# A change to a kernel

A Trainium2 kernel in Tile. Each change is traced through the code before it is run; then its result is given, and at the end why.

## The inputs

From the reference program:

~~~python
D_MODEL = 1024
BATCH = 1
SEQ = 128
DEPTH = 2
DEC_BATCH = 1
DEC_SEQ = 1024
PAST_LEN = 128
GRID_W = 64
POS_BASE = 10000.0
D_MIX = D_MODEL
W_GROUP = D_MIX // 4
N_DIR = 2
M_HEADS = 4
M_HD = W_GROUP // M_HEADS
M_CHUNK = 64
POOL_WINDOWS = (2, 4, 8, 16)
POOL_GC = W_GROUP // len(POOL_WINDOWS)
G_HEADS = 4
G_HD = W_GROUP // G_HEADS
G_CHUNK = 128
S_HEADS = 4
S_HD = W_GROUP // S_HEADS
S_GROUPS = 2
S_STATE = 128
S_CONV = 3
S_CHUNK = 64
D_FF = 2816
FFN_CONV = 3
ALPHA = (2 * DEPTH) ** 0.25
BETA = (8 * DEPTH) ** -0.25
LN_EPS = 1e-5
M_COLS = 4 * W_GROUP + 2 * N_DIR * M_HEADS
P_COLS = W_GROUP
G_COLS = 2 * W_GROUP
S_XBC = W_GROUP + 2 * S_GROUPS * S_STATE
S_COLS = W_GROUP + S_XBC + N_DIR * S_HEADS
D_IN = M_COLS + P_COLS + G_COLS + S_COLS
kernel_name = 'hybrid_mlstm_pool_gmlp_ssd_diffusion_step'
~~~

The reference program's inputs, by name, type and shape:

~~~text
x_prompt: float32 [1, 128, 1024]
x_sample: float32 [1, 1024, 1024]
state_mlstm_c: float32 [1, 2, 2, 4, 64, 64]
state_mlstm_n: float32 [1, 2, 2, 4, 64]
state_mlstm_m: float32 [1, 2, 2, 4]
state_ssd: float32 [1, 2, 2, 4, 64, 128]
c: float32 [1, 1024]
c_ctx: float32 [1024]
w_ada: float32 [2, 1024, 6144]
b_ada: float32 [2, 6144]
w_in: float32 [2, 1024, 2840]
b_igate: float32 [2, 2, 4]
b_fgate: float32 [2, 2, 4]
mlstm_norm_g: float32 [2, 256]
w_pool: float32 [2, 4, 64, 64]
pool_scale: float32 [2, 256]
w_spatial: float32 [2, 4, 128, 128]
b_spatial: float32 [2, 4, 128]
ssd_conv_w: float32 [2, 3, 768]
ssd_conv_b: float32 [2, 768]
ssd_dt_bias: float32 [2, 2, 4]
ssd_a_log: float32 [2, 2, 4]
ssd_d: float32 [2, 4]
ssd_norm_g: float32 [2, 256]
w_out: float32 [2, 1024, 1024]
ln1_g: float32 [2, 1024]
ln1_b: float32 [2, 1024]
ffn_w_up: float32 [2, 1024, 5632]
ffn_conv_w: float32 [2, 3, 5632]
ffn_conv_b: float32 [2, 5632]
ffn_w_down: float32 [2, 2816, 1024]
ln2_g: float32 [2, 1024]
ln2_b: float32 [2, 1024]
~~~

## The kernel

This version passes the check below. Parts that the changes do not touch are left out, as marked.

~~~python
import math
from contextlib import ExitStack
from itertools import chain
import concourse.bass as bass
import concourse.tile as tile
from concourse import mybir
from concourse._compat import with_exitstack
from concourse.masks import make_identity
F32 = mybir.dt.float32
F32R = mybir.dt.float32r
AF = mybir.ActivationFunctionType
ALU = mybir.AluOpType
ADD, SUB, MUL, MAX, MIN, POW = ALU.add, ALU.subtract, ALU.mult, ALU.max, ALU.min, ALU.pow
PS = bass.MemoryType.PSUM
P = 128
D = 1024
NL = 2
KD = D // P
NT = 9
CTX = 8
NCOL = 1160
NTOK = 1152
BLK = 386
HB = 290
HT = 2 * HB
AN = 1154
FF = 2816
NF = FF // P
EPS = 1e-5
WB = 4
ALPHA = (2 * NL) ** 0.25
NEG = -1e30
def hcol(i):
    return 2 + P * i if i < CTX else 1028
TOKP = (
# ... lines 36 to 39 left out
CONVP = (
# ... lines 41 to 45 left out
def kernel_body(ctx: ExitStack, tc: tile.TileContext, a, dump=None, layers=NL):
    nc = tc.nc
    V, S, G, T, Q = nc.vector, nc.scalar, nc.gpsimd, nc.tensor, nc.sync
    cp = ctx.enter_context(tc.tile_pool(name="const", bufs=1))
    hp = ctx.enter_context(tc.tile_pool(name="ht", bufs=1))
    wp = ctx.enter_context(tc.tile_pool(name="w", bufs=1))
    pp = ctx.enter_context(tc.tile_pool(name="psum", bufs=1, space=PS))
    def ps():
        return pp.tile([P, 512], F32, tag="ps", name="ps", bufs=5)
    def pf():
        return pp.tile([P, 512], F32, tag="pf", name="pf", bufs=3)
    def pool(name, side=None):
        return tc.tile_pool(name=name, bufs=1, side=side, reuse_waits="tile")
    pin = tc.keep_in_program_order
    xin = [tc.dram_tile([NTOK, D], F32, name=f"xin{l}") for l in range(layers)]
    xmid = [tc.dram_tile([NTOK, D], F32, name=f"xmid{l}") for l in range(layers)]
    gate_d = [tc.dram_tile([2, 2, D], F32, name=f"gate{l}") for l in range(layers)]
    rb_d = [tc.dram_tile([NT, 2, 2, 4, P], F32, name=f"rb{l}") for l in range(layers)]
    wc_d = [tc.dram_tile([2, 8, NT], F32, name=f"wc{l}") for l in range(layers)]
    ym_d = [tc.dram_tile([NT, P, 256], F32, name=f"ym{l}") for l in range(layers)]
    pl_d = [tc.dram_tile([P, 2, NTOK], F32, name=f"pl{l}") for l in range(layers)]
    gu_d = [tc.dram_tile([P, 2, NTOK], F32, name=f"gu{l}") for l in range(layers)]
    hs_d = [tc.dram_tile([P, KD, NCOL], F32, name=f"hs{l}") for l in range(layers)]
    act_d = [tc.dram_tile([NF, P, AN], F32, name=f"act{l}") for l in range(layers)]
    ident = cp.tile([P, P], F32, name="ident")
    make_identity(nc, ident)
    masks = cp.tile([P, 2, P], F32, name="masks")
    G.memset(masks, 0.0)
    G.affine_select(out=masks[:, 0, :], in_=masks[:, 0, :], compare_op=ALU.is_ge, fill=NEG,
                    base=0, pattern=[[1, P]], channel_multiplier=-1)
    G.affine_select(out=masks[:, 1, :], in_=masks[:, 1, :], compare_op=ALU.is_ge, fill=NEG,
                    base=0, pattern=[[-1, P]], channel_multiplier=1)
    pfac = cp.tile([P, 2, 7], F32, name="pfac")
    for m, rows in enumerate(((2, 4), (8, 16))):
        for hf, w in enumerate(rows):
            for j in range(1, w // 2):
                V.memset(pfac[64 * hf:64 * hf + 64, m, j - 1:j], w / (w - j))
    half = cp.tile([P, 4], F32, name="half")
    V.memset(half, -0.5)
    HH = hp.tile([P, KD, NCOL], F32R, name="HH")
    HL = hp.tile([P, KD, NCOL], F32R, name="HL")
    PADS = ((0, 2), (1026, 1028), (1156, 1160))
    def zero_pads():
        for h in (HH, HL):
            for c0, c1 in PADS:
                G.memset(h[:, :, c0:c1].bitcast(F32), 0.0)
    zero_pads()
    condw = cp.tile([P, 2 * KD + 30], F32, name="condw")
    G.memset(condw, 0.0)
    cond = condw[:, 0:2 * KD].rearrange("p (k c) -> p k c", c=2)
    pin(Q.dma_start(out=cond, in_=a["cond"]))
    S.activation(cond, cond, AF.Silu)
    pairs = cp.tile([P, 2], F32, name="pairs")
    V.tensor_reduce(pairs, ident.rearrange("p (q r) -> p r q", r=32)[:, 0:2, :], mybir.AxisListType.X, ADD)
    small = {}
    def load_small(l):
        small[l] = sp = cp.tile([P, 250], F32, name=f"pc{l}")
        pin(Q.dma_start(out=sp, in_=a["pcol"][l]))
        V.tensor_scalar(sp[:, 202 + 8:202 + 16], sp[:, 202 + 8:202 + 16], 1.0, None, ADD)
        V.tensor_scalar(sp[:, 202 + 32:202 + 40], sp[:, 202 + 32:202 + 40], 1.0, None, ADD)
        V.tensor_scalar(sp[:, 0:24], sp[:, 0:24], 0.5, None, MUL)
    MF = [cp.tile([P, 2, 4, KD], F32, name=f"mf{l}") for l in range(layers)]
    def wprep(src, n=D, pl=None, eng=G, bufs=None, hold=lambda b: b):
        bufs = bufs or (KD - WB if pl else WB)
        hi = (pl or wp).tile([P, D], F32R, tag="wh", name="wh", bufs=bufs)
        lo = (pl or wp).tile([P, D], F32R, tag="wl", name="wl", bufs=bufs)
        raw = wp.tile([P, D], F32, tag="wr", name="wr", bufs=2)[:, :n]
        hold(Q.dma_start(out=raw, in_=src))
        S.activation(hi[:, :n], raw, AF.Copy)
        eng.tensor_tensor(lo[:, :n], raw, hi.bitcast(F32)[:, :n], SUB)
        return hi, lo
    def mm(out, l, r, start, stop):
        T.matmul(out, l, r, start=start, stop=stop)
    def fm(out, w, c0, n, hold=None):
        wh, wl = w
        for k in range(KD):
            xh, xl = HH[:, k, c0:c0 + n], HL[:, k, c0:c0 + n]
            whk, wlk = wh[:, k * P:(k + 1) * P], wl[:, k * P:(k + 1) * P]
            b = T.matmul(out, whk, xh, start=k == 0, stop=False)
            if k == 0 and hold:
                hold(b)
            mm(out, whk, xl, False, False)
            mm(out, wlk, xh, False, k == KD - 1)
    def tm(out, i, slots, n, hold=None):
        c0 = hcol(i)
        for (wh, wl), k0, kn in slots:
            for q in range(kn):
                k = k0 + q
                xh, xl = HH[:, k, c0:c0 + P], HL[:, k, c0:c0 + P]
                b = T.matmul(out, xh, wh[:, q * n:(q + 1) * n], start=k == 0, stop=False)
                if k == 0 and hold:
                    hold(b)
                mm(out, xh, wl[:, q * n:(q + 1) * n], False, False)
                mm(out, xl, wh[:, q * n:(q + 1) * n], False, k == KD - 1)
    def bada(l, s):
        return small[l][:, 202 + 8 * s:202 + 8 * s + 8]
    SECT = {0: 0, 1: 1, 3: 2, 4: 3}
    def ada_pe(l, sects, tiles, row_tile):
        for s in sects:
            for hf in range(2):
# ... lines 146 to 171 left out
                else:
# ... lines 173 to 177 left out
                    Q.dma_start(out=gate_d[l][0 if s == 2 else 1, :, hf * 512:hf * 512 + 512], in_=brow)
    def rstd(out, var, scale=1.0):
        V.tensor_scalar(out, var, scale, EPS, MUL, ADD)
        G.tensor_tensor(out, out, half[:, 0:out.shape[-1]], POW)
    def stats(z, pl, bufs=2, rs=None):
        st = pl.tile([P, 2, 6], F32, tag="st", name="st", bufs=2)
        for h in range(2):
            V.bn_stats(st[:, h, :], z[:, h * 512:(h + 1) * 512])
        mv = pl.tile([P, 2], F32, tag="mv", name="mv", bufs=max(bufs, 3))
        V.bn_aggr(mv, st.rearrange("p a b -> p (a b)"))
        rs = pl.tile([P, 1], F32, tag="rs", name="rs", bufs=bufs) if rs is None else rs
        rstd(rs, mv[:, 1:2])
        nm = pl.tile([P, 1], F32, tag="nm", name="nm", bufs=bufs)
        V.tensor_scalar(nm, mv[:, 0:1], rs, -1.0, MUL, MUL)
        return rs, nm, mv[:, 0:1]
    def stats_s(z, pl):
        junk = pl.tile([P, D], F32, tag="junk", name="junk")
        sums = pl.tile([P, 2], F32, tag="mv", name="sums", bufs=3)
        S.activation(junk, z, AF.Copy, accum_out=sums[:, 0:1])
        V.tensor_scalar(sums[:, 0:1], sums[:, 0:1], -1.0 / D, None, MUL)
        S.activation(junk, z, AF.Square, bias=sums[:, 0:1], accum_out=sums[:, 1:2])
        rs = pl.tile([P, 1], F32, tag="rs", name="rs", bufs=2)
        rstd(rs, sums[:, 1:2], 1.0 / D)
        nm = pl.tile([P, 1], F32, tag="nm", name="nm", bufs=2)
        V.tensor_tensor(nm, sums[:, 0:1], rs, MUL)
        return rs, nm, sums[:, 0:1]
    def norm(out, z, rn):
        S.activation(out, z, AF.Identity, bias=rn[1], scale=rn[0])
    def to_ht(l, which, i, xh, pl, psf=None, both=False, dve=False, spill=None, hold=lambda b: b, eng=G):
# ... lines 207 to 209 left out
        for h in range(2):
            ks = slice(4 * h, 4 * h + 4)
            hf = pl.tile([P, 4, P], F32, tag="hf", name="hf", bufs=4 if both else 2)
# ... lines 213 to 229 left out
            eng.tensor_tensor(HL[:, ks, c0:c0 + P], hf, HH.bitcast(F32)[:, ks, c0:c0 + P], SUB)
    def load_ta(l, hold=lambda b: b):
        return [(wprep(a["wta"][l, :, k0 * 280:(k0 + kn) * 280], kn * 280, eng=V, hold=hold), k0, kn)
                for k0, kn in ((0, 3), (3, 3), (6, 2))]
    def view(t, shape):
        n = 1
        for s in shape[1:]:
            n *= s
        v = t[:, 0:n]
        ax = "abcd"[0:len(shape) - 1]
        if len(ax) > 1:
            v = v.rearrange(f"p ({' '.join(ax)}) -> p {' '.join(ax)}", **dict(zip(ax[1:], shape[2:])))
        return v
    def halves(t):
        return [t[:, 0:512], t[:, 512:D]]
    def open_layer(l):
        es = ExitStack()
        pl = es.enter_context(pool("gates", side="right"))
        rp = pl.tile([P, 548], F32, name="rp")
        pin(Q.dma_start(out=rp, in_=a["prow"][l].partition_broadcast(P)))
        bigs = lambda n: lambda shape, name: view(pl.tile([P, 2368], F32, tag=f"big{n}", name=name), shape)
        VX = bigs(0)([P, NT, 4, 65], "vx")
        V.memset(VX[:, :, :, 64:65], 1.0)
        GT = pl.tile([P, NT, 24], F32, name="gt")
        return es, rp, bigs, VX, GT
    def ta_tile(i, ta, rp, VX, GT, psf):
        p = psf()
        tm(p[:, 0:280], i, ta, 280)
        S.activation(VX[:, i, :, 0:64], p[:, 0:256].rearrange("p (h e) -> p h e", e=64), AF.Copy)
        V.tensor_tensor(GT[:, i, :], p[:, 256:280], rp[:, 0:24], ADD)
    lays, wqs = {}, {}
    dev = cp.tile([P, NT], F32, name="dev")
    with ExitStack() as es:
        lp = es.enter_context(pool("entry"))
        posr = lp.tile([16, 512], F32, name="posr")
        sel = lp.tile([16, D], F32, name="sel")
        posc = lp.tile([P, 512], F32, name="posc")
        pin(Q.dma_start(out=posr, in_=a["posr"]))
        pin(Q.dma_start(out=sel, in_=a["sel"]))
# ... lines 269 to 271 left out
        def enter(i):
            x = lp.tile([P, D], F32, tag="x", name="x", bufs=NT)
            pin(Q.dma_start(out=x, in_=a["x_sample"][i * P:(i + 1) * P, :] if i < CTX else a["x_prompt"]))
            if i < CTX:
                p = pf()
                T.matmul(p, sel[:, i * P:(i + 1) * P], posr, start=True, stop=True)
                G.tensor_tensor(x[:, 512:D], x[:, 512:D], posc, ADD)
                V.tensor_tensor(x[:, 0:512], x[:, 0:512], p, ADD)
            norm(x, x, stats(x, lp, rs=dev[:, i:i + 1]))
            xs.append(x)
        def section(s, hf):
            off = s * D + hf * 512
            p = ps()
            for k in range(0, KD, 2):
                raw = lp.tile([P, 2, 512], F32, tag="wa", name="wa", bufs=4)
# ... lines 287 to 291 left out
            rows = lp.tile([P, 2, 512], F32, tag="wa", name="wa", bufs=4)[:, 0]
# ... lines 293 to 298 left out
        def modulate(k):
            for i, n in ((0, 4), (4, 4), (8, 1)):
# ... lines 301 to 305 left out
                hf = lp.tile([P, 512], F32, tag="hf", name="hf", bufs=4)[:, 0:n * P]
# ... lines 307 to 313 left out
        def q_step(k):
            (wh, wl), ks = wqs[0][0], slice(k * P, (k + 1) * P)
            for j, p in enumerate(qb):
                c = slice(BLK * j, BLK * (j + 1))
                for n, (w, x) in enumerate(((wh, HH), (wh, HL), (wl, HH))):
                    mm(p[:, 0:BLK], w[:, ks], x[:, k, c], k + n == 0, k == KD - 1 and n == 2)
# ... lines 320 to 351 left out
        V.tensor_scalar(dev, dev, ALPHA, None, MUL)
        for l in range(1, layers):
            load_small(l)
    def layer(l):
        sp = small[l]
        for c0, c1 in PADS:
            pin(Q.dma_start(out=hs_d[l][:, :, c0:c1], in_=HH.bitcast(F32)[:, :, c0:c1]))
        es, rp, bigs, VX, GT = lays[l]
        mp = es.enter_context(pool("mix"))
        def big(slot, shape, name):
            if slot < 2:
                return bigs(slot)(shape, name)
            return view(mp.tile([P, 2368], F32, tag=f"big{slot}", name=name), shape)
        V.tensor_scalar(rp[:, 36:548], rp[:, 36:548], 0.5, None, MUL)
        S.activation(rp[:, 28:36], rp[:, 28:36], AF.Exp)
        V.tensor_scalar(rp[:, 28:36], rp[:, 28:36], -1.0, None, MUL)
        ng_m, ng_s, dsk, A8 = rp[:, 36:292], rp[:, 292:548], rp[:, 24:28], rp[:, 28:36]
        def ada_tile(q):
            if q % 2:
                return mp.tile([P, 1, 512], F32, tag="wa", name="wa", bufs=2)[:, 0]
            return mp.tile([P, 512], F32, tag="th", name="wa", bufs=2)
        ada = ada_pe(l, (2, 3, 4), ada_tile, lambda: ada_tile(1))
        def tick(n):
            for _ in range(n):
                next(ada, None)
        y = GT[:, :, 8:24]
        DT = mp.tile([P, NT, 16], F32, name="dt")
        GC = mp.tile([P, NT, 4, 2, 8], F32, name="gc")
        gx = big(4, [P, 10, 144], "gx")
        gs = gx[:, 5:10]
        gv = [gs[:, n, :].rearrange("p (a b) -> p a b", b=16) for n in range(5)]
        V.scalar_tensor_tensor(gv[0], y, -1.0, y, MUL, MAX)
        S.activation(gs[:, 0, :], gs[:, 0, :], AF.Exp, scale=-1.0)
        V.tensor_scalar(gs[:, 1, :], gs[:, 0, :], 2.0, None, ADD)
        V.reciprocal(gs[:, 1, :], gs[:, 1, :])
        z, z2, q = gs[:, 0, :], gs[:, 1, :], gs[:, 2, :]
        V.tensor_tensor(z, z, gs[:, 1, :], MUL)
        V.tensor_tensor(z2, z, z, MUL)
        V.tensor_scalar(q, z2, 1.0 / 17, None, MUL)
        for n in (15, 13, 11, 9, 7, 5, 3):
            V.scalar_tensor_tensor(q, q, 1.0 / n, z2, ADD, MUL)
        V.scalar_tensor_tensor(q, q, 1.0, z, ADD, MUL)
        V.tensor_scalar(gv[3], y, 0.0, None, MAX)
        V.tensor_scalar(gv[4], y, 0.0, None, MIN)
        V.scalar_tensor_tensor(DT, gv[2], 2.0, gv[3], MUL, ADD)
        XX = gx[:, 0:5].rearrange("p a b -> p (a b)").rearrange("p (a i c) -> p a i c", a=2, c=40)
        X1, X2 = XX[:, 0], XX[:, 1]
        G.memset(XX, 0.0)
        for d in range(2):
            o = 32 * d
            V.scalar_tensor_tensor(X1[:, :, o:o + 4], gv[2][:, :, 4 * d:4 * d + 4], -2.0,
                                   gv[4][:, :, 4 * d:4 * d + 4], MUL, ADD)
            V.tensor_tensor(X1[:, :, o + 4:o + 8], DT[:, :, 8 + 4 * d:12 + 4 * d],
                            A8[:, 4 * d:4 * d + 4].unsqueeze(1).to_broadcast([P, NT, 4]), MUL)
            V.tensor_copy(X2[:, :, o:o + 4], GT[:, :, 4 * d:4 * d + 4])
        R1 = big(3, [P, 2, NTOK], "r1")
        R2 = big(4, [P, 2, NTOK], "r2")
        R3 = big(5, [P, 2, NTOK], "r3")
        LFR, IGR, BR, MR, RR, RM = R1[:, 0, :], R1[:, 1, :], R2[:, 0, :], R2[:, 1, :], R3[:, 0, :], R3[:, 1, :]
        for x, r in ((X1, LFR), (X2, IGR)):
            for i0 in (0, 4, 8):
                p = ps()
                n = min(4, NT - i0)
                for i in range(i0, i0 + n):
                    T.transpose(p[0:40, (i - i0) * P:(i - i0 + 1) * P], x[:, i, :], ident)
                S.activation(r[0:40, i0 * P:(i0 + n) * P], p[0:40, 0:n * P], AF.Copy)
        G.memset(R2[0:40], 0.0)
        G.memset(RM[0:40], 1.0)
        RMv = RM.rearrange("p (i t) -> p i t", t=P)
        G.memset(RMv[0:8, :, 0:1], 0.0)
        G.memset(RMv[32:40, :, P - 1:P], 0.0)
        MM = mp.tile([40, 3, NT + 1], F32, tag="min", name="min_")
        MIN_, RL, WCR, MO = MM[:, 0, 0:NT], MM[:, 1, 0:NT], MM[:, 2, 0:NT], MM[:, 0:2, NT]
        G.memset(MM, 0.0)
        Q.dma_start(out=MIN_[0:4, 0:1], in_=a["sm_m"][l, 0])
        Q.dma_start(out=MIN_[32:36, 7:8], in_=a["sm_m"][l, 1])
        V.tensor_tensor_scan(BR[0:8, :], RM[0:8, :], LFR[0:8, :], 0.0, MUL, ADD)
        V.tensor_tensor_scan(BR[32:40, ::-1], RM[32:40, ::-1], LFR[32:40, ::-1], 0.0, MUL, ADD)
        V.tensor_tensor_scan(MR[0:4, 0:1024], LFR[0:4, 0:1024], IGR[0:4, 0:1024], MIN_[0:4, 0:1], ADD, MAX)
        V.tensor_tensor_scan(MR[32:36, 0:1024][:, ::-1], LFR[32:36, 0:1024][:, ::-1], IGR[32:36, 0:1024][:, ::-1],
                             MIN_[32:36, 7:8], ADD, MAX)
        V.tensor_tensor_scan(MR[0:4, 1024:NTOK], LFR[0:4, 1024:NTOK], IGR[0:4, 1024:NTOK], 0.0, ADD, MAX)
        V.tensor_tensor_scan(MR[32:36, 1024:NTOK][:, ::-1], LFR[32:36, 1024:NTOK][:, ::-1],
                             IGR[32:36, 1024:NTOK][:, ::-1], 0.0, ADD, MAX)
        tv = lambda r: r.rearrange("p (i t) -> p i t", t=P)
        V.tensor_copy(MIN_[0:4, 1:8], tv(MR)[0:4, 0:7, P - 1])
        V.tensor_copy(MIN_[32:36, 0:7], tv(MR)[32:36, 1:8, 0])
        V.tensor_tensor(RR[0:40], BR[0:40], MR[0:40], SUB)
        for ty in range(2):
            for d in range(2):
                o = 32 * d + 4 * ty
                Q.dma_start(out=rb_d[l][:, ty, d].rearrange("i h t -> h i t"), in_=tv(RR)[o:o + 4])
        V.tensor_copy(RL[0:8, :], tv(RR)[0:8, :, P - 1])
        V.tensor_copy(RL[32:40, :], tv(RR)[32:40, :, 0])
        V.tensor_tensor(IGR[0:40], IGR[0:40], BR[0:40], SUB)
        V.tensor_tensor(tv(LFR)[0:40], tv(RR)[0:40], MIN_.unsqueeze(2).to_broadcast([40, NT, P]), ADD)
        V.tensor_tensor(tv(BR)[0:40], tv(IGR)[0:40], RL.unsqueeze(2).to_broadcast([40, NT, P]), ADD)
        V.tensor_copy(MO[0:4, 0:1], MR[0:4, NTOK - 1:NTOK])
        V.tensor_copy(MO[32:36, 1:2], MR[32:36, 1024:1025])
        Q.dma_start(out=a["o_m"][l, 0], in_=MO[0:4, 0:1])
        Q.dma_start(out=a["o_m"][l, 1], in_=MO[32:36, 1:2])
        S.activation(LFR[0:40], LFR[0:40], AF.Exp)
        S.activation(BR[0:40], BR[0:40], AF.Exp)
        S.activation(MR[0:40], MR[0:40], AF.Exp, scale=-1.0)
        V.tensor_tensor(WCR, RL, MIN_, ADD)
        S.activation(WCR, WCR, AF.Exp)
        for d in range(2):
            Q.dma_start(out=wc_d[l][d], in_=WCR[32 * d:32 * d + 8, :])
        WCM = mp.tile([P, 2, 2, NT], F32, name="wcm")
        WCS = mp.tile([P, 2, 4, NT], F32, name="wcs")
        for d in range(2):
            for par in range(2):
                Q.dma_start(out=WCM[64 * par:64 * par + 64, d],
                            in_=wc_d[l][d, 0:4].rearrange("(a b) i -> b a i", b=2)[par].partition_broadcast(64))
            Q.dma_start(out=WCS[:, d], in_=wc_d[l][d, 4:8].partition_broadcast(P))
        for i0 in range(0, NT, 3):
            p = ps()
            for i in range(i0, i0 + 3):
                for n, r in enumerate((IGR, LFR, BR, MR)):
                    o = ((i - i0) * 4 + n) * 40
                    T.transpose(p[:, o:o + 40], r[0:40, i * P:(i + 1) * P], ident[0:40, 0:40])
            pv = p[:, 0:480].rearrange("p (n c) -> p n c", c=40)
            gcv = GC[:, i0:i0 + 3].rearrange("p i q d h -> p (i q) d h")
            V.tensor_copy(gcv[:, :, 0, :], pv[:, :, 0:8])
            V.tensor_copy(gcv[:, :, 1, :], pv[:, :, 32:40])
        if dump is not None:
            dump("gc", GC.rearrange("p a b c d -> p (a b c d)"))
            dump("dt", DT.rearrange("p a b -> p (a b)"))
        def fm_block(w, j, pieces, dst, scale=1.0):
            p = pf()
            fm(p[:, 0:BLK], w, BLK * j, BLK)
            for c0, c1, t0 in pieces:
                S.activation(dst[:, t0:t0 + c1 - c0], p[:, c0:c1], AF.Copy, scale=scale)
            tick(1)
        QT, KT = big(1, [P, 2, NTOK], "qt") if l else QT0, big(2, [P, 2, NTOK], "kt")
# ... lines 487 to 495 left out
        def tok(i):
            return slice(i * P, (i + 1) * P)
        def bc(ap, shape):
            return ap.to_broadcast(shape)
        def decay(i, ty, d):
            e = mp.tile([P, 4, P], F32, tag="e", name="e", bufs=3)
            Q.dma_start(out=e, in_=rb_d[l][i, ty, d].partition_broadcast(P))
            G.tensor_tensor(e, e, masks[:, d].unsqueeze(1).to_broadcast([P, 4, P]), ADD)
            for h in range(4):
                S.activation(e[:, h, :], e[:, h, :], AF.Exp, bias=GC[:, i, 0, d, 4 * ty + h:4 * ty + h + 1])
            return e
        def mlstm_a(MS):
            Q.dma_start(out=MS[:, 0, :, 0, :], in_=a["sm_c"][l, :, :, 0, :])
            Q.dma_start(out=MS[:, 7, :, 1, :], in_=a["sm_c"][l, :, :, 1, :])
            for i in range(NT):
                p = ps()
                for m in range(2):
                    T.transpose(p[:, m * P:(m + 1) * P], KT[:, m, tok(i)], ident)
                kt = mp.tile([P, 256], F32, tag="kt", name="kt", bufs=3)
                S.activation(kt, p[:, 0:256], AF.Copy)
                vw = mp.tile([P, 2, 4, 65], F32, tag="t2", name="vw", bufs=2)
                for d in range(2):
                    G.tensor_tensor(vw[:, d], VX[:, i],
                                    GC[:, i, 2, d, 0:4].unsqueeze(2).to_broadcast([P, 4, 65]), MUL)
                u = ps()
                uv = u[:, 0:260].rearrange("p (a d e) -> p a d e", a=2, d=2)
                for h in range(4):
                    o = 64 * (h % 2)
                    T.matmul(uv[o:o + 64, h // 2], kt[:, h * 64:(h + 1) * 64], vw[:, :, h, :], start=True, stop=True)
                if i == CTX:
                    co = mp.tile([P, 260], F32, tag="hn", name="co")
                    S.activation(co, u[:, 0:260], AF.Copy)
                    Q.dma_start(out=a["o_c"][l], in_=co)
                    yield
# ... lines 530 to 542 left out
        def mlstm_b(MS, i):
# ... lines 544 to 548 left out
            ns = mp.tile([P, 2, 4, 65], F32, tag="t2", name="ns", bufs=2)
# ... lines 550 to 575 left out
            rd = mp.tile([P, 2, 4], F32, tag="rd", name="rd", bufs=2)
# ... lines 577 to 579 left out
            hn = mp.tile([P, 2, 4, 64], F32, tag="hn", name="hn")
            G.tensor_tensor(hn, ns[:, :, :, 0:64], rd.unsqueeze(3).to_broadcast([P, 2, 4, 64]), MUL)
            hs = mp.tile([P, 256], F32, tag="hs", name="hs", bufs=2)
            V.tensor_tensor(hs, hn[:, 0].rearrange("p a b -> p (a b)"), hn[:, 1].rearrange("p a b -> p (a b)"), ADD)
            st = mp.tile([P, 4, 6], F32, tag="hst", name="hst", bufs=2)
            mv = mp.tile([P, 4, 2], F32, tag="hmv", name="hmv", bufs=2)
# ... lines 586 to 589 left out
            rs = mp.tile([P, 4], F32, tag="hrs", name="hrs", bufs=2)
# ... lines 591 to 612 left out
        def pooling():
            PL = big(4, [P, 2, 1176], "pl")
# ... lines 615 to 626 left out
            PB = big(5, [P, 2, N0], "pb")
# ... lines 628 to 650 left out
        def pool_mix():
            wpl = mp.tile([P, 2, P], F32, tag="wpl", name="wpl")
            Q.dma_start(out=wpl, in_=a["w_pool"][l])
            (PL, PB), = pooled
            for m in range(2):
                for s0, n, t0 in ((8, 512, 0), (520, 512, 512), (1040, P, 1024)):
                    p = pf()
                    T.matmul(p[:, 0:n], wpl[:, m, :], PL[:, m, s0:s0 + n], start=True, stop=True)
                    S.activation(PB[:, m, t0:t0 + n], p[:, 0:n], AF.Copy, scale=sp[:, 24 + m:25 + m])
                Q.dma_start(out=pl_d[l][:, m, :], in_=PB[:, m, 0:NTOK])
            yield
        def gmlp_u():
            for m in range(2):
                w = wprep(a["wfm"][l, 12 + m])
                for j, pieces in TOKP:
                    p = pf()
                    fm(p[:, 0:BLK], w, BLK * j, BLK)
                    g = mp.tile([P, BLK], F32, tag="t2", name="gu", bufs=2)
                    S.activation(g, p[:, 0:BLK], AF.Copy)
                    for c0, c1, t0 in pieces:
                        Q.dma_start(out=gu_d[l][:, m, t0:t0 + c1 - c0], in_=g[:, c0:c1])
                    yield
        def gmlp_v():
            wsp = mp.tile([P, 4, P], F32, name="wsp")
            Q.dma_start(out=wsp, in_=a["w_sp"][l])
            bsp = mp.tile([P, 2, P], F32, tag="wpl", name="bsp")
# ... lines 677 to 681 left out
            for i in range(NT + 1):
                if i < NT:
                    p = pf()
                    tm(p[:, 0:256], i, tg, 256)
                    st = mp.tile([P, 6], F32, tag="gst", name="gst", bufs=2)
                    mv = mp.tile([P, 2], F32, tag="gmv", name="gmv", bufs=2)
                    rs = mp.tile([P, 1], F32, tag="grs", name="grs", bufs=2)
# ... lines 689 to 691 left out
                    vn = mp.tile([P, 256], F32, tag="hs", name="vn", bufs=2)
                    V.tensor_scalar(vn, p[:, 0:256], mv[:, 0:1], rs, SUB, MUL)
                if prev is not None:
                    gu = mp.tile([P, 2, P], F32, tag="kt", name="gut", bufs=3)
# ... lines 696 to 701 left out
                    b = mp.tile([P, 2, P], F32, tag="kt", name="gb", bufs=3)
# ... lines 703 to 708 left out
        def run(g, n=1):
            for _ in range(n):
                next(g, None)
        def conv_bx():
            BT, XS = big(5, [P, 2, NTOK], "bt"), big(4, [P, 2, NTOK], "xs")
            ssd_in.extend((BT, XS))
            for m in range(2):
                yield from fm_conv(6 + m, 2 + m, BT[:, m, :])
            for m in range(2):
                yield from fm_conv(4 + m, m, XS[:, m, :])
# ... lines 719 to 721 left out
        MS = big(3, [P, 8, 2, 2, 65], "ms")
# ... lines 723 to 735 left out
        BT, XS = ssd_in
        CT = big(2, [P, 2, NTOK], "ct")
        WSD = mp.tile([P, NT, 2, 4], F32, name="wsd")
        DTS = DT[:, :, 8:16].rearrange("p i (d h) -> p i d h", d=2)
        V.tensor_tensor(WSD, GC[:, :, 2, :, 4:8], DTS, MUL)
        XT = big(3, [P, NT, 256], "xt")
        SS = [big(0, [P, 8, 256], "sf"), big(1, [P, 8, 256], "sb")]
        for d in range(2):
            Q.dma_start(out=SS[d][:, 7 * d, :], in_=a["s_ssd"][l, d])
        def ssd_s(i, bt, xw):
# ... lines 746 to 750 left out
            if i == CTX:
                so = mp.tile([P, 512], F32, tag="hn", name="so")
# ... lines 753 to 759 left out
        def ssd_a():
            prev = None
            for i in range(NT + 1):
                if i < NT:
# ... lines 764 to 767 left out
                    bt = mp.tile([P, 256], F32, tag="kt", name="btk", bufs=3)
                    S.activation(bt, p[:, 0:256], AF.Copy)
                    S.activation(XT[:, i, :], p[:, 256:512], AF.Copy)
                    xw = mp.tile([P, 2, 4, 64], F32, tag="t2", name="xw", bufs=2)
# ... lines 772 to 777 left out
            for i in range(7):
                for d, cur, nxt in ((0, i, i + 1), (1, 7 - i, 6 - i)):
                    t = mp.tile([P, 4, 64], F32, tag="hs", name="sst", bufs=2)
# ... lines 781 to 783 left out
        def pair(i):
            return YP[:, i % 4]
# ... lines 786 to 798 left out
        def ssd_y(i, e):
# ... lines 800 to 807 left out
            if i < CTX:
# ... lines 809 to 813 left out
                yi = mp.tile([P, 2, 4, 64], F32, tag="hn", name="yi")
# ... lines 815 to 818 left out
        def load_gates():
            return [(wprep(a["wto"][l, :, s * D:(s + 1) * D]), 2 * s, 2) for s in range(4)]
        def gate_mm(i, to):
            p = pf()
            tm(p, i, to, 512, pin)
            return p
        def gate_a(i, p):
            ym = pair(i)[:, 0]
            th = (mp.tile([P, 1, 512], F32, tag="wa", name="th", bufs=2)[:, 0] if i % 2 else
                  mp.tile([P, 512], F32, tag="th", name="th", bufs=2))
            Q.dma_start(out=ym, in_=ym_d[l][i])
            S.activation(th, p, AF.Tanh, scale=0.5)
            V.scalar_tensor_tensor(ym, th[:, 0:256], 1.0, ym, ADD, MUL)
            zz = th[:, 256:512]
            V.scalar_tensor_tensor(zz, zz, 1.0, p[:, 256:512], ADD, MUL)
            return zz
        def load_pg(i):
            pg = [mp.tile([P, 2, P], F32, tag=t, name="pg", bufs=n) for t, n in (("kt", 3), ("hs", 2))]
            Q.dma_start(out=pg[0], in_=pl_d[l][:, :, tok(i)])
            Q.dma_start(out=pg[1], in_=gu_d[l][:, :, tok(i)])
            return pg
        def gate_b(i, zz, pg):
# ... lines 841 to 843 left out
            ssq = mp.tile([P, 2], F32, tag="ssq", name="ssq", bufs=2)
# ... lines 845 to 847 left out
            rs = mp.tile([P, 2], F32, tag="srs", name="srs", bufs=2)
# ... lines 849 to 876 left out
        YP = big(4, [P, 4, 2, 256], "yp")
# ... lines 878 to 894 left out
        def row(pl, tag, src, bufs=1):
            t = pl.tile([P, D], F32, tag=tag, name=tag, bufs=bufs)
            Q.dma_start(out=t, in_=src.partition_broadcast(P))
            return t
# ... lines 899 to 904 left out
        def project(tiles):
            ps_ = [[ps(), ps()] for _ in tiles]
            for k in range(KD):
                for i, p in zip(tiles, ps_):
                    c0 = hcol(i)
                    (wh, wl), xh, xl = wo[k], HH[:, k, c0:c0 + P], HL[:, k, c0:c0 + P]
                    for x, w in ((xh, wh), (xh, wl), (xl, wh)):
                        for h in range(2):
                            mm(p[h], x, w[:, h * 512:(h + 1) * 512], k == 0 and w is wh and x is xh, k == KD - 1 and x is xl)
            return ps_
        def residual(i, p):
            g1 = g1l if i < CTX else g1c
            z = op.tile([P, D], F32, tag="z", name="z", bufs=3)
            x = op.tile([P, D], F32, tag="x", name="x", bufs=3)
            Q.dma_start(out=x, in_=xin[l][i * P:(i + 1) * P, :])
            for h in range(2):
                V.tensor_tensor(z[:, h * 512:(h + 1) * 512], p[h], g1[:, h * 512:(h + 1) * 512], MUL)
            V.scalar_tensor_tensor(z, x, ALPHA if l else dev[:, i:i + 1], z, MUL, ADD)
            return z, x, stats(z, op)
        def affine(i, z, x, rn):
            norm(x, z, rn)
            V.tensor_tensor(x, x, lng, MUL)
            (V if i >= 7 else G).tensor_tensor(x, x, lnb, ADD)
            Q.dma_start(out=xmid[l][i * P:(i + 1) * P, :], in_=x)
        NP = 2
        w0, u0 = {}, {}
        def row_tile(name="row"):
            return up_.tile([P, NCOL], F32, tag="row", name=name, bufs=6)
        def plain(f, j, hold=lambda b: b):
            if f not in w0:
                w0[f] = [wprep(a["wup"][l, f + NF * part], eng=V) for part in range(2)]
                u0[f] = row_tile("ug"), row_tile("uv")
            for part in range(2):
                p = pf()
                fm(p[:, 0:HB], w0[f][part], HB * j, HB)
                hold(S.activation(u0[f][part][:, HB * j:HB * (j + 1)], p[:, 0:HB], AF.Copy))
# ... lines 941 to 969 left out
        def hi_lo(hi, lo, src, eng=V):
            S.activation(hi, src, AF.Copy)
            eng.tensor_tensor(lo, src, hi.bitcast(F32), SUB)
        def tbuf(n, dt=F32R):
            return (up_ if n < 4 else tpl).tile([P, 2, HB], dt, tag=f"t{n}", name="tc", bufs=1)
        def sum_tile():
            return up_.tile([P, D], F32, tag="sw", name="sw")
        TC = {}
# ... lines 978 to 1005 left out
        def cw(f, part):
            m = f + NF * part
            return sp[:, 26 + 4 * m:30 + 4 * m]
# ... lines 1009 to 1024 left out
        def pieces(f, out):
            rg, rv = (wp.tile([P, D], F32, tag="wr", name="wr", bufs=2) for _ in range(2))
# ... lines 1027 to 1030 left out
            def put(src):
                n = len(out)
                if n % 2 == 0:
                    slots.append([wp.tile([P, D], F32R, tag=t, name=t, bufs=WB) for t in ("wh", "wl")])
                hi, lo = (x[:, h0 if n % 2 == 0 else h1] for x in slots[-1])
                hi_lo(hi, lo, src)
                out.append((hi, lo))
# ... lines 1038 to 1055 left out
        def product(out, w, xh, xl, first):
            wh, wl = w
            for k in range(4):
                ks = slice(k * P, (k + 1) * P)
                for n, (x, y) in enumerate(((wh, xh), (wh, xl), (wl, xh))):
                    T.matmul(out, x[:, ks], y[k], start=first and k + n == 0, stop=k == 3 and n == 2,
                             skip_group_check=not first)
        def seven(f, w, ug, uv):
            A, B, C, E = {}, {}, {}, {}
# ... lines 1065 to 1070 left out
            for n, (bank, x, first) in enumerate(steps):
# ... lines 1072 to 1075 left out
                for b in range(2):
                    o1, o2 = slice(HB * b, HB * (b + 1)), slice(HT + HB * b, HT + HB * (b + 1))
                    q = bank[b]
                    if n == 0:
                        s1[b] = up_.tile([P, HB], F32, tag="s1", name="s1", bufs=2)
                        S.activation(s1[b], q, AF.Copy)
                    elif n == 1:
                        s2[b] = up_.tile([P, HB], F32, tag="s2", name="s2", bufs=2)
# ... lines 1084 to 1120 left out
        def act_split(f, r):
            hi, lo = (x[:, f % 8, :] for x in (HH, HL))
            hi_lo(hi[:, 2:2 + AN], lo[:, 2:2 + AN], r, G if f % 2 else V)
            return hi, lo
        def wdn(f, pl=None):
            return wprep(a["wdn"][l, f * P:(f + 1) * P, :], pl=pl, eng=G if f % 2 else V, bufs=3 if pl else WB)
        def ahead():
            def load(f):
                rows.append(row_tile("ar")[:, 0:AN])
                Q.dma_start(out=rows[-1], in_=act_d[l][f])
# ... lines 1131 to 1166 left out
        ACC = cpool.tile([P, NT, D], F32, name="acc")
        rp = tes.enter_context(pool("ada"))
        def act_load(f):
            r = ap.tile([P, AN], F32, tag="row", name="ar", bufs=3)
            Q.dma_start(out=r, in_=act_d[l][f])
            return act_split(f, r)
        def down(fs_, acts, ws, i, mode, p=None, last=True):
            c0 = hcol(i)
            more, p = p is not None, p or [ps(), ps()]
# ... lines 1176 to 1192 left out
        def wide():
            return rp.tile([P, D], F32, tag="wa", name="wa", bufs=3)
        twin = []
        def ada_tile(q):
            if q % 2 == 0:
                twin[:] = halves(wide())
            return twin[q % 2]
# ... lines 1200 to 1202 left out
        def stage(gi):
            if gi < len(groups):
                pl = w2 if gi % 2 else None
                loaded[gi] = [act_load(f) for f in groups[gi]], [wdn(f, pl) for f in groups[gi]]
        for gi, fl in enumerate(groups):
# ... lines 1208 to 1216 left out
            if gi == len(groups) - 3:
# ... lines 1218 to 1220 left out
                for i in range(NT):
                    down(fl, at, ws, i, "add")
                    if i in (0, CTX):
                        g2 = rp.tile([P, D], F32, tag="g2", name="g2")
# ... lines 1225 to 1241 left out
            for i in range(NT + 3):
# ... lines 1243 to 1254 left out
                if 1 <= i <= NT:
                    g2 = g2l if i < NT else g2c
                    o = ACC[:, i - 1, :]
                    for h in range(2):
                        hs = slice(h * 512, (h + 1) * 512)
                        z = tp.tile([P, 512], F32, tag="zr", name="zr", bufs=2)
# ... lines 1261 to 1288 left out
def _layouts(x):
    import numpy as np
    L = NL
# ... lines 1292 to 1330 left out
    def enc(n):
        ang = np.arange(n, dtype=np.float32)[:, None] * fr[None, :]
        return np.concatenate([np.sin(ang), np.cos(ang)], -1).astype(np.float32)
# ... lines 1334 to 1336 left out
_OUTS = {
# ... lines 1338 to 1343 left out
def kernel(**inputs):
# ... lines 1345 to 1349 left out
    for name, v in _layouts(inputs).items():
        arrays[f"in_{name}"] = v
        args[name] = nc.dram_tensor(f"in_{name}", v.shape, mybir.dt.from_np(v.dtype), kind="ExternalInput").ap()
    for name, shape in _OUTS.items():
        args[name] = nc.dram_tensor(f"out_{name}", shape, F32, kind="ExternalOutput").ap()
# ... lines 1355 to 1358 left out
    L = NL
# ... lines 1360 to 1370 left out
~~~

## The check

Each version is built for the chip and then run in the instruction-level simulator with its race detector on. The run must end, and the outputs must be finite and agree with the reference within bounds. A version can fail by a data race, a semaphore race, a deadlock, NaN or inf, wrong values, a read of memory that it has not written, or a refusal by the build. The simulator fills memory that was never written with NaN and refuses most reads of bytes that still belong to an earlier tile. Tile gives a tile its slot at its first write; tiles of one tag take their slots in the order in which the code first writes them, while other ready work may be reordered; a deadlock over slots is found when the kernel is built. The race detector takes semaphore waits and drains, with what follows from them, as order. Queue order serves between TensorE's matmuls and transposes, except in the row-tile case below; on another engine it does not order a compute instruction's write after an earlier compute instruction's read, whatever the distance. It also counts as data races, when nothing orders them, two engines on one PSUM bank and 32-partition quadrant, reads included; two matmuls from different row tiles of one tiling mode into one bank and quadrant; and two Pool instructions in which different Q7 cores both read or both write the same 16 partitions, the cores being counted from each operand's start partition. A wait on an engine's compute instruction covers its earlier compute instructions. Most reads of SBUF or PSUM bytes last written under another tensor's name are refused, padding included.

## Change 1, to the kernel above

~~~diff
--- before.py
+++ after.py
@@ -60,8 +60,7 @@
     xin = [tc.dram_tile([NTOK, D], F32, name=f"xin{l}") for l in range(layers)]
     xmid = [tc.dram_tile([NTOK, D], F32, name=f"xmid{l}") for l in range(layers)]
     gate_d = [tc.dram_tile([2, 2, D], F32, name=f"gate{l}") for l in range(layers)]
-    rb_d = [tc.dram_tile([NT, 2, 2, 4, P], F32, name=f"rb{l}") for l in range(layers)]
-    wc_d = [tc.dram_tile([2, 8, NT], F32, name=f"wc{l}") for l in range(layers)]
+    rb_d = [tc.dram_tile([2, NT, 2, 4, P], F32, name=f"rb{l}") for l in range(layers)]
     ym_d = [tc.dram_tile([NT, P, 256], F32, name=f"ym{l}") for l in range(layers)]
     pl_d = [tc.dram_tile([P, 2, NTOK], F32, name=f"pl{l}") for l in range(layers)]
     gu_d = [tc.dram_tile([P, 2, NTOK], F32, name=f"gu{l}") for l in range(layers)]
@@ -377,8 +376,24 @@
         y = GT[:, :, 8:24]
         DT = mp.tile([P, NT, 16], F32, name="dt")
         GC = mp.tile([P, NT, 4, 2, 8], F32, name="gc")
-        gx = big(4, [P, 10, 144], "gx")
-        gs = gx[:, 5:10]
+        gx = big(4, [P, 2368], "gx")
+        gs = gx[:, 720:1440].rearrange("p (n c) -> p n c", c=144)
+        XF = gx[:, 0:288]
+        XX = XF.rearrange("p (x d i h) -> p x d i h", x=2, d=2, h=8)
+        NR = 8 * NT
+        ones, selT, mrow, sel8 = gx[:, 1440:1568], gx[0:40, 1568:1640], gx[0:NR, 1640:1649], gx[0:NR, 1656:1664]
+        neg, zc = gx[0:NR, 1664:1665], gx[0:NR, 1665:1666]
+        G.memset(ones, 1.0)
+        G.memset(zc, 0.0)
+        G.memset(selT, 0.0)
+        G.memset(XX[:, 1, :, :, 4:8], 0.0)
+        for o in (0, 32):
+            V.tensor_copy(selT[o:o + 8].rearrange("p (i h) -> p i h", h=8),
+                          ident[o:o + 8, o:o + 8].unsqueeze(1).to_broadcast([8, NT, 8]))
+        V.tensor_reduce(mrow, ident[0:NR, 0:NR].rearrange("p (i h) -> p i h", h=8), mybir.AxisListType.X, ADD)
+        V.tensor_reduce(sel8, ident[0:NR, 0:NR].rearrange("p (i h) -> p h i", h=8), mybir.AxisListType.X, ADD)
+        V.tensor_reduce(neg, sel8[:, 0:4], mybir.AxisListType.X, ADD)
+        V.tensor_scalar(neg, neg, -1.0, None, MUL)
         gv = [gs[:, n, :].rearrange("p (a b) -> p a b", b=16) for n in range(5)]
         V.scalar_tensor_tensor(gv[0], y, -1.0, y, MUL, MAX)
         S.activation(gs[:, 0, :], gs[:, 0, :], AF.Exp, scale=-1.0)
@@ -394,86 +409,77 @@
         V.tensor_scalar(gv[3], y, 0.0, None, MAX)
         V.tensor_scalar(gv[4], y, 0.0, None, MIN)
         V.scalar_tensor_tensor(DT, gv[2], 2.0, gv[3], MUL, ADD)
-        XX = gx[:, 0:5].rearrange("p a b -> p (a b)").rearrange("p (a i c) -> p a i c", a=2, c=40)
-        X1, X2 = XX[:, 0], XX[:, 1]
-        G.memset(XX, 0.0)
         for d in range(2):
-            o = 32 * d
-            V.scalar_tensor_tensor(X1[:, :, o:o + 4], gv[2][:, :, 4 * d:4 * d + 4], -2.0,
+            V.scalar_tensor_tensor(XX[:, 0, d, :, 0:4], gv[2][:, :, 4 * d:4 * d + 4], -2.0,
                                    gv[4][:, :, 4 * d:4 * d + 4], MUL, ADD)
-            V.tensor_tensor(X1[:, :, o + 4:o + 8], DT[:, :, 8 + 4 * d:12 + 4 * d],
+            V.tensor_tensor(XX[:, 0, d, :, 4:8], DT[:, :, 8 + 4 * d:12 + 4 * d],
                             A8[:, 4 * d:4 * d + 4].unsqueeze(1).to_broadcast([P, NT, 4]), MUL)
-            V.tensor_copy(X2[:, :, o:o + 4], GT[:, :, 4 * d:4 * d + 4])
-        R1 = big(3, [P, 2, NTOK], "r1")
-        R2 = big(4, [P, 2, NTOK], "r2")
-        R3 = big(5, [P, 2, NTOK], "r3")
-        LFR, IGR, BR, MR, RR, RM = R1[:, 0, :], R1[:, 1, :], R2[:, 0, :], R2[:, 1, :], R3[:, 0, :], R3[:, 1, :]
-        for x, r in ((X1, LFR), (X2, IGR)):
-            for i0 in (0, 4, 8):
-                p = ps()
-                n = min(4, NT - i0)
-                for i in range(i0, i0 + n):
-                    T.transpose(p[0:40, (i - i0) * P:(i - i0 + 1) * P], x[:, i, :], ident)
-                S.activation(r[0:40, i0 * P:(i0 + n) * P], p[0:40, 0:n * P], AF.Copy)
-        G.memset(R2[0:40], 0.0)
-        G.memset(RM[0:40], 1.0)
-        RMv = RM.rearrange("p (i t) -> p i t", t=P)
-        G.memset(RMv[0:8, :, 0:1], 0.0)
-        G.memset(RMv[32:40, :, P - 1:P], 0.0)
-        MM = mp.tile([40, 3, NT + 1], F32, tag="min", name="min_")
-        MIN_, RL, WCR, MO = MM[:, 0, 0:NT], MM[:, 1, 0:NT], MM[:, 2, 0:NT], MM[:, 0:2, NT]
+            V.tensor_copy(XX[:, 1, d, :, 0:4], GT[:, :, 4 * d:4 * d + 4])
+        RT = big(3, [P, 9, 256], "r")[0:NR]
+        two = lambda n: RT[:, n, :].rearrange("p (d t) -> p d t", d=2)
+        LF, IG, MX, RR, E1, E2, E3 = [two(n) for n in (0, 1, 4, 5, 6, 7, 8)]
+        BM = RT[:, 2:4, :].rearrange("p d (q t) -> p d q t", q=2)
+        p = ps()
+        for n in range(4):
+            T.transpose(p[0:NR, n * P:(n + 1) * P], XF[:, n * NR:(n + 1) * NR], ident)
+        S.activation(RT[:, 0:2].rearrange("p a t -> p (a t)"), p[0:NR], AF.Copy)
+        MM = mp.tile([P, 3, NT], F32, tag="min", name="min_")
+        M8, mn, wc, junk = MM[0:40, 0:2], MM[0:NR, 2, 0:2], MM[0:NR, 2, 2:4], gx[0:NR, 1920:1920 + NT]
         G.memset(MM, 0.0)
-        Q.dma_start(out=MIN_[0:4, 0:1], in_=a["sm_m"][l, 0])
-        Q.dma_start(out=MIN_[32:36, 7:8], in_=a["sm_m"][l, 1])
-        V.tensor_tensor_scan(BR[0:8, :], RM[0:8, :], LFR[0:8, :], 0.0, MUL, ADD)
-        V.tensor_tensor_scan(BR[32:40, ::-1], RM[32:40, ::-1], LFR[32:40, ::-1], 0.0, MUL, ADD)
-        V.tensor_tensor_scan(MR[0:4, 0:1024], LFR[0:4, 0:1024], IGR[0:4, 0:1024], MIN_[0:4, 0:1], ADD, MAX)
-        V.tensor_tensor_scan(MR[32:36, 0:1024][:, ::-1], LFR[32:36, 0:1024][:, ::-1], IGR[32:36, 0:1024][:, ::-1],
-                             MIN_[32:36, 7:8], ADD, MAX)
-        V.tensor_tensor_scan(MR[0:4, 1024:NTOK], LFR[0:4, 1024:NTOK], IGR[0:4, 1024:NTOK], 0.0, ADD, MAX)
-        V.tensor_tensor_scan(MR[32:36, 1024:NTOK][:, ::-1], LFR[32:36, 1024:NTOK][:, ::-1],
-                             IGR[32:36, 1024:NTOK][:, ::-1], 0.0, ADD, MAX)
-        tv = lambda r: r.rearrange("p (i t) -> p i t", t=P)
-        V.tensor_copy(MIN_[0:4, 1:8], tv(MR)[0:4, 0:7, P - 1])
-        V.tensor_copy(MIN_[32:36, 0:7], tv(MR)[32:36, 1:8, 0])
-        V.tensor_tensor(RR[0:40], BR[0:40], MR[0:40], SUB)
-        for ty in range(2):
-            for d in range(2):
-                o = 32 * d + 4 * ty
-                Q.dma_start(out=rb_d[l][:, ty, d].rearrange("i h t -> h i t"), in_=tv(RR)[o:o + 4])
-        V.tensor_copy(RL[0:8, :], tv(RR)[0:8, :, P - 1])
-        V.tensor_copy(RL[32:40, :], tv(RR)[32:40, :, 0])
-        V.tensor_tensor(IGR[0:40], IGR[0:40], BR[0:40], SUB)
-        V.tensor_tensor(tv(LFR)[0:40], tv(RR)[0:40], MIN_.unsqueeze(2).to_broadcast([40, NT, P]), ADD)
-        V.tensor_tensor(tv(BR)[0:40], tv(IGR)[0:40], RL.unsqueeze(2).to_broadcast([40, NT, P]), ADD)
-        V.tensor_copy(MO[0:4, 0:1], MR[0:4, NTOK - 1:NTOK])
-        V.tensor_copy(MO[32:36, 1:2], MR[32:36, 1024:1025])
-        Q.dma_start(out=a["o_m"][l, 0], in_=MO[0:4, 0:1])
-        Q.dma_start(out=a["o_m"][l, 1], in_=MO[32:36, 1:2])
-        S.activation(LFR[0:40], LFR[0:40], AF.Exp)
-        S.activation(BR[0:40], BR[0:40], AF.Exp)
-        S.activation(MR[0:40], MR[0:40], AF.Exp, scale=-1.0)
-        V.tensor_tensor(WCR, RL, MIN_, ADD)
-        S.activation(WCR, WCR, AF.Exp)
+        Q.dma_start(out=M8[0:4, 0, 0:1], in_=a["sm_m"][l, 0])
+        Q.dma_start(out=M8[32:36, 1, 7:8], in_=a["sm_m"][l, 1])
+        last = (P - 1, 0)
+        rev = (lambda x: x, lambda x: x[:, ::-1])
         for d in range(2):
-            Q.dma_start(out=wc_d[l][d], in_=WCR[32 * d:32 * d + 8, :])
+            V.tensor_tensor_scan(rev[d](BM[:, d, 0]), rev[d](LF[:, d]), zc.to_broadcast([NR, P]), 0.0, ADD, ADD)
+            V.tensor_tensor_scan(rev[d](BM[:, d, 1]), rev[d](LF[:, d]), rev[d](IG[:, d]), NEG, ADD, MAX)
+        DQ = gx[0:NR, 1700:1736].rearrange("p (d q i) -> p d q i", d=2, q=2)
+        p = ps()
+        for d in range(2):
+            V.tensor_tensor(DQ[:, d], mrow.unsqueeze(1).to_broadcast([NR, 2, NT]),
+                            BM[:, d, :, last[d]].unsqueeze(2).to_broadcast([NR, 2, NT]), MUL)
+            T.matmul(p[32 * d:32 * d + 8, 0:2 * NT], sel8, DQ[:, d].rearrange("p q i -> p (q i)"), start=True, stop=True)
+        BT8 = gx[0:40, 1900:1900 + NT]
+        for o in (0, 32):
+            V.tensor_copy(BT8[o:o + 4], p[o:o + 4, 0:NT])
+        V.tensor_tensor_scan(M8[0:4, 0, 1:8], BT8[0:4, 0:7], p[0:4, NT:NT + 7], M8[0:4, 0, 0:1], ADD, MAX)
+        V.tensor_tensor_scan(M8[32:36, 1, 0:7][:, ::-1], BT8[32:36, 1:8][:, ::-1], p[32:36, NT + 1:NT + 8][:, ::-1],
+                             M8[32:36, 1, 7:8], ADD, MAX)
+        p = ps()
+        T.matmul(p[0:NR, 0:2 * NT], selT, M8.rearrange("p d i -> p (d i)"), start=True, stop=True)
+        for d in range(2):
+            V.scalar_tensor_tensor(junk, p[0:NR, d * NT:(d + 1) * NT], 1.0, mrow, MUL, MUL, accum_out=mn[:, d:d + 1])
+            V.scalar_tensor_tensor(MX[:, d], BM[:, d, 0], mn[:, d:d + 1], BM[:, d, 1], ADD, MAX)
+        V.scalar_tensor_tensor(RR, MX, neg, BM[:, :, 0], MUL, ADD)
+        for d in range(2):
+            Q.dma_start(out=rb_d[l][d].rearrange("i y h t -> (i y h) t"), in_=RR[:, d])
+            Q.dma_start(out=a["o_m"][l, d], in_=MX[64:68, d, last[d]:last[d] + 1])
+        V.tensor_tensor(IG, IG, BM[:, :, 0], SUB)
+        for d in range(2):
+            rl = RR[:, d, last[d]:last[d] + 1]
+            S.activation(E1[:, d], RR[:, d], AF.Exp, bias=mn[:, d:d + 1])
+            S.activation(E2[:, d], IG[:, d], AF.Exp, bias=rl)
+            V.tensor_tensor(wc[:, d:d + 1], rl, mn[:, d:d + 1], ADD)
+        S.activation(E3, MX, AF.Exp, scale=neg)
+        S.activation(wc, wc, AF.Exp)
+        for d in range(2):
+            p = ps()
+            for n, r in enumerate((IG, E1, E2, E3)):
+                T.transpose(p[:, n * NR:(n + 1) * NR], r[:, d], ident[0:NR, 0:NR])
+            V.tensor_copy(GC[:, :, :, d, :].rearrange("p i q h -> p q i h"),
+                          p[:, 0:4 * NR].rearrange("p (q i h) -> p q i h", q=4, h=8))
         WCM = mp.tile([P, 2, 2, NT], F32, name="wcm")
         WCS = mp.tile([P, 2, 4, NT], F32, name="wcs")
+        WD = gx[0:NR, 1740:1884].rearrange("p (d c) -> p d c", d=2)
+        p = ps()
         for d in range(2):
-            for par in range(2):
-                Q.dma_start(out=WCM[64 * par:64 * par + 64, d],
-                            in_=wc_d[l][d, 0:4].rearrange("(a b) i -> b a i", b=2)[par].partition_broadcast(64))
-            Q.dma_start(out=WCS[:, d], in_=wc_d[l][d, 4:8].partition_broadcast(P))
-        for i0 in range(0, NT, 3):
-            p = ps()
-            for i in range(i0, i0 + 3):
-                for n, r in enumerate((IGR, LFR, BR, MR)):
-                    o = ((i - i0) * 4 + n) * 40
-                    T.transpose(p[:, o:o + 40], r[0:40, i * P:(i + 1) * P], ident[0:40, 0:40])
-            pv = p[:, 0:480].rearrange("p (n c) -> p n c", c=40)
-            gcv = GC[:, i0:i0 + 3].rearrange("p i q d h -> p (i q) d h")
-            V.tensor_copy(gcv[:, :, 0, :], pv[:, :, 0:8])
-            V.tensor_copy(gcv[:, :, 1, :], pv[:, :, 32:40])
+            V.tensor_scalar(WD[:, d], ident[0:NR, 0:NR], wc[:, d:d + 1], None, MUL)
+            T.matmul(p[:, d * NR:(d + 1) * NR], ones[0:NR], WD[:, d], start=True, stop=True)
+        pv = p[:, 0:2 * NR].rearrange("p (d i h) -> p d h i", d=2, h=8)
+        for par in range(2):
+            o = slice(64 * par, 64 * par + 64)
+            V.tensor_copy(WCM[o], pv[o, :, par:4:2])
+        V.tensor_copy(WCS, pv[:, :, 4:8])
         if dump is not None:
             dump("gc", GC.rearrange("p a b c d -> p (a b c d)"))
             dump("dt", DT.rearrange("p a b -> p (a b)"))
@@ -499,7 +505,7 @@
             return ap.to_broadcast(shape)
         def decay(i, ty, d):
             e = mp.tile([P, 4, P], F32, tag="e", name="e", bufs=3)
-            Q.dma_start(out=e, in_=rb_d[l][i, ty, d].partition_broadcast(P))
+            Q.dma_start(out=e, in_=rb_d[l][d, i, ty].partition_broadcast(P))
             G.tensor_tensor(e, e, masks[:, d].unsqueeze(1).to_broadcast([P, 4, P]), ADD)
             for h in range(4):
                 S.activation(e[:, h, :], e[:, h, :], AF.Exp, bias=GC[:, i, 0, d, 4 * ty + h:4 * ty + h + 1])
~~~

### Trace

1. The hunks, in order.
- `rb_d` becomes `[2, NT, 2, 4, P]`, direction first, and `wc_d` is dropped.
- `gx` becomes the flat big4 slot, 2368 columns. New sub-ranges: XF 0:288, gs 720:1440, ones 1440:1568, selT 1568:1640, mrow 1640:1649, sel8 1656:1664, neg 1664, zc 1665, DQ 1700:1736, WD 1740:1884, BT8 1900:1909, junk 1920:1929.
- R1, R2 and R3 (big3, big4, big5) become one `RT` in big3, 72 partitions of (chunk, head).
- `MM` (tag min) becomes `[P, 3, NT]`. `M8`, `mn` and `wc` are views of it.
- Row scans become per-chunk scans, a chunk-level scan over 7 columns, two selector matmuls and a max.
- GC comes from 72-row transposes; WCM and WCS come from a ones matmul instead of DRAM.
- `decay` reads `rb_d[l][d, i, ty]`.

2. Space and overlap. gx ranges in column order end at 288, 1440, 1568, 1640, 1649, 1664, 1665, 1666, 1736, 1884, 1909, 1929; none overlap and all stay under 2368. RT needs 9*256 = 2304 of 2368. MM takes 27 words against 30. Nothing grows.

3. Do the selectors hold what the matmuls need? `ident[0:NR, 0:NR]` viewed (i h) and reduced over h gives mrow[(i,h), i'] = 1 where i' = i. Viewed "h i" and reduced over i it gives sel8, 1 where the head matches. `neg` sums sel8 columns 0:4, then is multiplied by -1: -1 on heads 0..3, 0 on heads 4..7. selT is zeroed on 40 partitions, then rows 0:8 and 32:40 receive the 8x8 identity nine times. Rows 8..31 are zero, not unwritten. Both copies have input and output starting in the same quadrant.

4. Who writes XF before the transposes? Index (x, d, i, h): x=0 heads 0:4 by the first scalar_tensor_tensor, x=0 heads 4:8 by the A8 product, x=1 heads 0:4 from GT, x=1 heads 4:8 by `G.memset(XX[:, 1, :, :, 4:8], 0.0)`. All 288 columns are covered. Transpose n reads columns 72n..72n+71, that is (x,d) = (0,0), (0,1), (1,0), (1,1). `p[0:NR]` then has all 512 columns written and goes to RT[:, 0:2], so LF is row block 0 and IG block 1, each (d t). This matches `two`.

5. Chunk scans. The first gives state = LF + state + 0, a cumulative sum restarting per partition, which is what the old RM mask did. `zc` is written on rows 0:72. The second is max(LF + state, IG) from -1e30: its first value is IG, finite. For d=1 output and both varying inputs are reversed; the constant zero needs no reversal. SBUF inputs start at partition 0.

6. Chunk totals. DQ[:, d] is mrow times BM at t = 127 for d=0 and t = 0 for d=1, shape [72, 2, 9]. The matmul has K=72, M=8, N=18, into partitions 0:8 and 32:40 of one bank. Is the bank safe? The two outputs are in different quadrants and both contract from row 0, so row tiles do not differ; each start clears its own quadrant only, as the Trainium skill's PSUM page states. Columns 0:9 are totals of B, 9:18 the local maxima.

7. Carry scan, d=0: M8 column 1 = max(B0 + M_in0, mloc0), up to column 7 from inputs 6. Inputs BT8[0:7] and p[9:16] have seven elements each. d=1 reversed: column 6 from input 7, column 0 from input 1; p[10:17] is inputs 1..7. Initial columns 0 and 7 arrive by DMA after the memset, a tracked overwrite. Column 8 stays 0, the old `0.0` start of the prompt. Only one tensor input is in PSUM, within the PSUM page's limit of one for VectorE. The d=1 operands all begin at partition 32.

8. Spreading back. selT.T @ M8 with K=40: row (i,h), column (d,i') gets M8[h,d,i'] + M8[32+h,d,i']. For d=0 the second term is memset zero; for d=1 the first is. Heads 4..7 give 0. Then `scalar_tensor_tensor(junk, p, 1.0, mrow, MUL, MUL, accum_out=...)` has one nonzero term per row. Does accum_out add, or fold with op1, giving a product of zeros? No printed line settles it for this instruction; `gate_b` is left out. The ordinary sum gives m_in, so the intent fits, and some doubt remains. Had op1 been the fold, mn would be zero.

9. Formulas. MX = max(B + m_in, mloc) equals the old running max. For heads 4..7, IG = 0 and LF <= 0, so mloc = 0 and MX = 0; RR = B + 0. For heads 0..3, RR = B - MX. E1 = exp(RR + m_in), E2 = exp(IG - B + RL), E3 = exp(neg*MX), 1 for the SSD heads as before. Could an exponent overflow? RR + m_in <= 0 and E2's argument is at most 0 for mLSTM heads, so no new inf. `IG` is rewritten before E2 reads it.

10. Outputs and DRAM. `MX[64:68, d, last]` is i=8, heads 0..3, at t=127 or t=0: the old NTOK-1 and 1024. `rb_d[l][d]` flattened (i y h) is 72 rows with head = 4y + h, the row order of RR. `decay` gets [4, P] for (d, i, ty). This index change is consistent.

11. GC. The order IG, E1, E2, E3 equals the old IGR, LFR, BR, MR. Each d writes 288 columns of one bank, 1152 bytes. The copy has three free dims (q, i, h), and source and destination both run q, i, h.

12. WCM and WCS. WD = diag(wc), contracted with 72 rows of ones, gives wc in every partition, columns (d i h). WCM[64 par + .., d, a, i] reads head par + 2a, as "(a b) i -> b a i" did. WCS reads heads 4:8. `ones` is memset on all rows. Zero times wc stays zero because wc <= 1.

13. Order and slots. Removed DRAM round-trip waits went with wc_d itself. Every engine crossing is on Tile tiles, tracked including same-bank PSUM pairs. New Pool memsets all start at partition 0, so cores match. gx's life in big4 now lasts until WD's matmul; the next big4 tile (`PL`) comes later in the code, and no gx use follows it. At most one or two ps tiles of five are live here. No printed later line uses `wc_d`, `tv` or R1..R3; left-out lines cannot be judged.

14. Weighing: no fault closes against the code. The riskiest new access is the accum_out into `mn`, where the mask `mrow` leaves one term for a sum. Next is the 32-partition output of the sel8 matmul, closed by the distinct quadrants in `p[32 * d:32 * d + 8, 0:2 * NT]`. The forecast is that the version agrees with the reference.

Verdict before the run: it passes the check (chance of passing: 79 in 100).

### Result

The version passed the check. It also gave the right result on a Trainium2 chip.

## Why change 1 passed

A near version failed with a data race:

~~~text
PsumBankConflict: PSUM bank conflict (core 0): PE WRITE(ps_1019) and the earlier PE WRITE(ps_1019) both use PSUM bank 7, partitions 0-31, and nothing orders them: the earlier instruction is PE instruction #494 and engine PE is only synchronized with PE instructions through #488. PSUM collision: two Tensor Engine matmuls from different row tiles (stationary operands at SBUF partitions 0 and 32, tiling mode 32x128) write the same PSUM bank quadrant (partitions 0-71 and 0-71) without ordering. The PE array runs different row tiles of one tiling mode concurrently; on trn2 this is NRT error 1004 (PSUM_COLLISION) at 4 or more fp32 columns per matmul and silently wrong sums at 1-2 columns.
[cut]
~~~

From that version to this one:

~~~diff
--- before.py
+++ after.py
@@ -386,4 +386,5 @@
         G.memset(ones, 1.0)
         G.memset(zc, 0.0)
+        G.memset(selT, 0.0)
         G.memset(XX[:, 1, :, :, 4:8], 0.0)
         for o in (0, 32):
@@ -423,9 +424,9 @@
             T.transpose(p[0:NR, n * P:(n + 1) * P], XF[:, n * NR:(n + 1) * NR], ident)
         S.activation(RT[:, 0:2].rearrange("p a t -> p (a t)"), p[0:NR], AF.Copy)
-        MM = mp.tile([P, 3, NT + 1], F32, tag="min", name="min_")
-        M8, mn, wc, junk = MM[0:40, 0, 0:NT], MM[0:NR, 1, 0:2], MM[0:NR, 1, 2:4], MM[0:NR, 2, 0:NT]
+        MM = mp.tile([P, 3, NT], F32, tag="min", name="min_")
+        M8, mn, wc, junk = MM[0:40, 0:2], MM[0:NR, 2, 0:2], MM[0:NR, 2, 2:4], gx[0:NR, 1920:1920 + NT]
         G.memset(MM, 0.0)
-        Q.dma_start(out=M8[0:4, 0:1], in_=a["sm_m"][l, 0])
-        Q.dma_start(out=M8[32:36, 7:8], in_=a["sm_m"][l, 1])
+        Q.dma_start(out=M8[0:4, 0, 0:1], in_=a["sm_m"][l, 0])
+        Q.dma_start(out=M8[32:36, 1, 7:8], in_=a["sm_m"][l, 1])
         last = (P - 1, 0)
         rev = (lambda x: x, lambda x: x[:, ::-1])
@@ -442,12 +443,11 @@
         for o in (0, 32):
             V.tensor_copy(BT8[o:o + 4], p[o:o + 4, 0:NT])
-        V.tensor_tensor_scan(M8[0:4, 1:8], BT8[0:4, 0:7], p[0:4, NT:NT + 7], M8[0:4, 0:1], ADD, MAX)
-        V.tensor_tensor_scan(M8[32:36, 0:7][:, ::-1], BT8[32:36, 1:8][:, ::-1], p[32:36, NT + 1:NT + 8][:, ::-1],
-                             M8[32:36, 7:8], ADD, MAX)
+        V.tensor_tensor_scan(M8[0:4, 0, 1:8], BT8[0:4, 0:7], p[0:4, NT:NT + 7], M8[0:4, 0, 0:1], ADD, MAX)
+        V.tensor_tensor_scan(M8[32:36, 1, 0:7][:, ::-1], BT8[32:36, 1:8][:, ::-1], p[32:36, NT + 1:NT + 8][:, ::-1],
+                             M8[32:36, 1, 7:8], ADD, MAX)
         p = ps()
+        T.matmul(p[0:NR, 0:2 * NT], selT, M8.rearrange("p d i -> p (d i)"), start=True, stop=True)
         for d in range(2):
-            T.matmul(p[0:NR, 16 * d:16 * d + NT], selT[32 * d:32 * d + 8], M8[32 * d:32 * d + 8], start=True, stop=True)
-        for d in range(2):
-            V.scalar_tensor_tensor(junk, p[0:NR, 16 * d:16 * d + NT], 1.0, mrow, MUL, MUL, accum_out=mn[:, d:d + 1])
+            V.scalar_tensor_tensor(junk, p[0:NR, d * NT:(d + 1) * NT], 1.0, mrow, MUL, MUL, accum_out=mn[:, d:d + 1])
             V.scalar_tensor_tensor(MX[:, d], BM[:, d, 0], mn[:, d:d + 1], BM[:, d, 1], ADD, MAX)
         V.scalar_tensor_tensor(RR, MX, neg, BM[:, :, 0], MUL, ADD)
~~~

The easiest place to break is the spread of the carried maxima back to 72 rows. Both directions sit at partitions 0 and 32, and both results go to `p[0:NR]` in one bank. The near version used two matmuls, with `selT[32 * d:32 * d + 8]` as stationary operand. Its message gives stationary starts 0 and 32, mode 32x128, both writing partitions 0-71, unordered. Of the lines that differ, only those two matmuls, for d=0 and d=1, have these starts and write these partitions, and the repair removes them. Disjoint columns do not help.

The deciding rule comes from the message and the PSUM page: matmuls from different row tiles of one mode may not write one bank and quadrant unordered. At 9 fp32 columns each, the message's chip case is error 1004.

Here one matmul, `T.matmul(p[0:NR, 0:2 * NT], selT, M8...`, contracts 40 rows from partition 0, so no second row tile exists. It is right because `G.memset(selT, 0.0)` clears rows 8 to 31, `G.memset(MM, 0.0)` clears M8, and each direction has its own plane of M8, zero on the other's rows. Dropping either memset was not run. The `sel8` pair shares stationary start 0 and writes different quadrants.

The trace in hindsight. Step 8 decided it, with step 3: one 40-row product in which the other direction's term is zero. Neither asked whether that matmul shares a bank and quadrant with one from another row tile; step 6 asked it only of `sel8`, correctly. Step 14 is false in "the 32-partition output of the sel8 matmul": `p[32 * d:32 * d + 8, 0:2 * NT]` is 8 partitions per matmul, as step 6 says. The recounts of 2304, 27 against 30, 288 columns and 1152 bytes hold. The result settles step 8's open doubt: `accum_out` gives the sum that the intent needs. Step 13's end of gx's life rests partly on left-out lines.

To carry over. When per-direction matmuls on rows 0 and 32 write one PSUM tile, check the start partition of each stationary operand, not only the output columns. If they are merged into one contraction, check that the rows between and the other direction's rows are written as zeros.
